# A change to a kernel

A Trainium2 kernel in raw Bass. Each change is traced through the code before it is run; then its result is given, and at the end why.

## The inputs

From the reference program:

~~~python
D_MODEL = 2048
BATCH = 1
SEQ = 256
DEPTH = 1
CONV_DIM = D_MODEL
CONV_WIDTH = 3
GDN_K_HEADS = 16
GDN_V_HEADS = 32
GDN_K_DIM = D_MODEL // GDN_K_HEADS
GDN_V_DIM = D_MODEL // GDN_V_HEADS
GDN_QK_WIDTH = GDN_K_HEADS * GDN_K_DIM
GDN_V_WIDTH = GDN_V_HEADS * GDN_V_DIM
GDN_CONV_WIDTH = 4
GDN_CHUNK = 64
FOX_HEADS = 16
FOX_DIM = D_MODEL // FOX_HEADS
FOX_WIDTH = FOX_HEADS * FOX_DIM
Q_BLOCK = 128
D_FF = 4 * D_MODEL
LN_EPS = 1e-5
NORM_EPS = 1e-6
DEEPNORM_ALPHA = (2 * DEPTH) ** 0.25
DEEPNORM_BETA = (8 * DEPTH) ** -0.25
SPLIT_SIZES = (CONV_DIM, CONV_DIM, CONV_DIM,
               GDN_QK_WIDTH, GDN_QK_WIDTH, GDN_V_WIDTH, GDN_V_WIDTH,
               GDN_V_HEADS, GDN_V_HEADS,
               FOX_WIDTH, FOX_WIDTH, FOX_WIDTH, FOX_HEADS,
               D_MODEL, D_MODEL, D_MODEL)
IN_WIDTH = sum(SPLIT_SIZES)
kernel_name = 'hybrid_conv_gdn_fox_gated_merge_deepnorm_adaln'
~~~

The reference program's inputs, by name, type and shape:

~~~text
x: float32 [1, 256, 2048]
c: float32 [1, 2048]
w_ada: float32 [1, 2048, 12288]
b_ada: float32 [1, 12288]
w_in: float32 [1, 2048, 26704]
conv_w: float32 [1, 3, 2048]
gdn_conv_w: float32 [1, 4, 6144]
gdn_a_log: float32 [1, 32]
gdn_dt_bias: float32 [1, 32]
gdn_norm_w: float32 [1, 64]
fox_f_bias: float32 [1, 16]
w_branch_a: float32 [1, 2048, 2048]
w_branch_b: float32 [1, 2048, 2048]
w_branch_c: float32 [1, 2048, 2048]
w_o: float32 [1, 2048, 2048]
ln1_g: float32 [1, 2048]
ln1_b: float32 [1, 2048]
w_ff1: float32 [1, 2048, 8192]
w_ff2: float32 [1, 8192, 2048]
ln2_g: float32 [1, 2048]
ln2_b: float32 [1, 2048]
~~~

## The kernel

This version passes the check below. Parts that the changes do not touch are left out, as marked.

~~~python
import concourse.bass as bass
from concourse import mybir
from contextlib import ExitStack
import math
F32 = mybir.dt.float32
F32R = mybir.dt.float32r
ALU = mybir.AluOpType
ACT = mybir.ActivationFunctionType
P = 128
S = 256
MT = S // P
D = 2048
KT = D // P
NC = 512
NCH = D // NC
BPC = NC // P
UK = 2
UPJ = KT // UK
RAWS = 4
PARTS = 4
LEAD = 3
U2 = 4
DFF = 4 * D
# ... lines 24 to 32 left out
TAPS_A, TAPS_G = 3, 4
LN_EPS, NORM_EPS = 1e-5, 1e-6
LOG_TERMS = 8
ALPHA = 2.0 ** 0.25
BIG = 1e30
NMOD = 6 * NCH
NMOD_FIRST = 2 * NCH
# ... lines 40 to 51 left out
MODS = 2
MMODS = NMOD - NMOD_FIRST - MODS * NCH
MAIN_RAW = MAIN_UNITS + MODS * UPJ
MOD_AFTER = (5, 7, 9, 11, 13, 15, 18, 21, 45, 47, 49, 51, 53, 55, 57, 60)
MERGES = 3 * NCH
MERGE_UNITS = MERGES * 2 * UPJ
# ... lines 58 to 60 left out
R_MERGE = R_MAIN + NCH * MAIN_RAW
R_OUT = R_MERGE + MERGE_UNITS + MMODS * UPJ
R_FF = R_OUT + NCH * UPJ
J_MERGE = NCH * len(MAIN_JOBS)
J_OUT = J_MERGE + 3 * NCH * 2
J_FF = J_OUT + NCH
FFQ = DFF // D
FF_JOBS = 2 * NCH
# ... lines 69 to 71 left out
AT_W, AT_D = (86, 91), (88, 93)
AT_Y, AT_Z, AT_X, AT_O = (95, 102), (96, 103), (98, 105), (99, 106)
AT_KS, AT_FK = 100, 108
# ... lines 75 to 80 stand in the diff
        g, half = divmod(n, 2)
        for m in range(UPJ):
            if half == 0 and g and m == UPJ // 2:
# ... lines 84 to 103 left out
def plain_place(u):
# ... lines 105 to 107 left out
        self.sem, self.per, self.made = sem, per, 0
    def value(self, i, k):
        return i * self.per + k
class Order:
    def __init__(self, eng, sem):
        self.eng, self.sem, self.base, self.i, self.pad, self.n, self.last = eng, sem, 0, 0, 0, 0, None
    def begin(self, i, pad):
        self.i, self.pad, self.n, self.last = i, pad, 0, None
    def do(self, ins, sig=None, k=None):
        if sig is None:
            self.n += 1
            ins.then_inc(self.sem, 1)
            self.last = (self.sem, self.i * self.pad + (self.base + self.n))
        else:
            sig.made += 1
            ins.then_inc(sig.sem, 1)
            self.last = (sig.sem, sig.value(self.i, k))
    def do_count(self, ins, sem, value):
        ins.then_inc(sem, 1)
        self.last = (sem, value)
    def after(self):
        if self.last is not None:
            self.eng.wait_ge(self.last[0], self.last[1])
            self.last = None
    def end(self, passes=1):
        assert self.n <= self.pad, (self.n, self.pad)
        self.after()
        if self.n:
            self.eng.wait_ge(self.sem, self.i * self.pad + (self.base + self.n))
        if self.pad > self.n:
            self.eng.sem_inc(self.sem, self.pad - self.n)
        self.base += passes * self.pad
        self.i = 0
def layer_program(nc, x, c, w_ada, b_ada, w_in, conv_w, gdn_conv_w, gdn_a_log, gdn_dt_bias,
# ... lines 142 to 144 left out
    with ctx:
# ... lines 146 to 157 left out
        w_hi = sb("w_hi", [P, PARTS, UK, NC], F32R)
        w_lo = sb("w_lo", [P, PARTS, UK, NC], F32R)
        u_hi = sb("u_hi", [P, KT, S], F32R)
        u_lo = sb("u_lo", [P, KT, S], F32R)
# ... lines 162 to 169 left out
        FQ = sb("FQ", [P, BPC, S])
        FK = sb("FK", [P, BPC, S])
# ... lines 172 to 174 left out
        TT = sb("TT", [P, KPC, QH, P])
# ... lines 176 to 184 left out
        VB = [VC[:, h, :].rearrange("p (t r c) -> p t r c", t=MT, r=2) for h in range(KPC)]
# ... lines 186 to 214 left out
        cur_cwa = sb("cur_cwa", [P, TAPS_A, BPC])
        eps_b = sb("eps_b", [P, 3])
# ... lines 217 to 239 left out
        z_hi = sb("z_hi", [P, KT, S], F32R, at=tmp_at)
        z_lo = sb("z_lo", [P, KT, S], F32R, at=tmp_at + 16384)
        merged = sb("merged", [P, MT, D], at=tmp_at + 32768)
        sig = sb("sig", [P, MT, NC], at=tmp_at + 49152)
        gated = sb("gated", [P, MT, NC], at=tmp_at + 53248)
        x1 = sb("x1", [P, MT, D], at=y_at)
        xr = sb("xr", [P, MT, D], at=y_at + 16384)
        gate_b = sb("gate_b", [P, D], at=y_at + 32768)
        u2_ring = sb("u2_ring", [P, U2, NC], at=y_at + 32768)
        ln_g = sb("ln_g", [P, D], at=y_at + 40960)
        ln_b = sb("ln_b", [P, D], at=tmp_at + 49152)
        gate2_b = sb("gate2_b", [P, D], at=tmp_at + 32768)
        ff_part = sb("ff_part", [P, MT, NC], at=tmp_at + 32768 + 8192)
        stats = sb("stats", [P, MT, NCH, 6], at=tmp_at + 57344)
        aggr = sb("aggr", [P, MT, 2], at=tmp_at + 57344 + 256)
        rstd = sb("rstd", [P, MT], at=tmp_at + 57344 + 288)
# ... lines 256 to 259 left out
        acc = [ctx.enter_context(nc.psum_tensor(f"acc{p}", [P, MT, NC], F32)) for p in range(2)]
        bank = [ctx.enter_context(nc.psum_tensor(f"bank{p}", [P, NC], F32)) for p in range(4)]
# ... lines 262 to 264 left out
        raw_free, hi_ready, lo_ready, units_used = (
            signal(n) for n in ("raw_free", "hi_ready", "lo_ready", "units_used"))
        acc_free = [signal(f"acc_free{p}") for p in range(2)]
        own = {n: ctx.enter_context(nc.semaphore(f"{n}_order")) for n in ("act", "dve", "pool")}
        met = {n: signal(f"{n}_met") for n in ("pe", "act", "dve", "pool")}
        c_in, x_in, p_in, g_in, ws_in, ln_in, stored, slots_granted, beta_out, beta_in, decay_out = (
            signal(n) for n in ("c_in", "x_in", "p_in", "g_in", "ws_in", "ln_in", "stored", "slots_granted",
# ... lines 272 to 275 left out
        N = {}
        for name, per in dict(
# ... lines 278 to 284 stand in the diff
                d_made=4, decay_made=4, kk_done=4, low_made=4, it_masked=4, tt_zero=1, yn_zero=1,
                inv_made=1, t_turned=2 * len(LEVELS), w_done=4 * len(LEVELS), w_made=4 * len(LEVELS),
                d_done=4 * len(LEVELS), tt_made=4 * len(LEVELS), vb_made=4,
                y_done=4 * MT, yn_made=4 * MT, z_done=4 * MT, r_made=4 * MT, x_done=4 * MT, vn_made=4 * MT,
                vs_made=4, s_made=4, ks_done=4, r1_made=4, qs_made=4, in_done=4 * MT, o0_made=4, o1_made=4,
# ... lines 290 to 296 stand in the diff
                macc_full=1, mcol_full=1, mod_full=1).items():
            N[name] = signal(name, per)
# ... lines 299 to 303 left out
        w_ff1_t = w_ff1[0].rearrange("(k p) n -> p k n", p=P)
# ... lines 305 to 323 left out
        def job_wait(eng, j):
            eng.wait_ge(units_used.sem, j * UPJ + (PARTS + UPJ))
        @block.sync
        def _(sp):
            def load(r, rl, src, k0, col):
                if not isinstance(col, int):
                    col = sp.snap(col)
                if not isinstance(k0, int):
                    k0 = sp.snap(k0)
                sp.wait_ge(raw_free.sem, r + 1)
                if isinstance(r, int) and RAWS <= r < len(FIRST) + RAWS:
                    kind, n, m = FIRST[r - RAWS]
                    if kind == "m":
                        sp.wait_ge(N["raw_summed"].sem, n * UPJ + m + 1)
                sp.sem_inc(slots_granted.sem, 1)
                sp.dma_start(raw[:, rl % RAWS, :, :], src[:, bass.ds(k0, UK), bass.ds(col, NC)]
                             ).then_inc(raw_ready[rl % RAWS].sem, 16)
# ... lines 341 to 379 left out
            with sp.Fori(0, NCH // 2) as i:
                for u in range(2 * UPJ):
                    load(i * (2 * UPJ) + (R_OUT + u), u, w_o_t, UK * (u % UPJ), i * (2 * NC) + u // UPJ * NC)
            with sp.Fori(0, FFQ) as q:
                for j in range(FF_JOBS):
                    for u in range(UPJ):
                        r = q * (FF_JOBS * UPJ) + (R_FF + j * UPJ + u)
                        if j < NCH:
# ... lines 388 to 395 stand in the diff
            sp.wait_ge(stored.sem, 16 * MT)
        @block.gpsimd
        def _(pool):
            o = Order(pool, own["pool"])
            g = nc.gpsimd
            o.begin(0, 60)
            o.do(g.memset(ident[:, :], 0.0))
# ... lines 403 to 463 left out
        def _(act):
            o = Order(act, own["act"])
            a = nc.scalar
            def activate(dst, src, func, name=None, k=None, **kw):
                o.do(a.activation(dst, src, func, **kw), N[name] if name else None, k)
            def hi_unit(n, u, r, rl):
                act.wait_ge(raw_ready[rl % RAWS].sem, r)
                act.wait_ge(units_used.sem, n + 1)
                a.activation(w_hi[:, u % PARTS, :, :], raw[:, rl % RAWS, :, :], ACT.Copy).then_inc(hi_ready.sem, 1)
            def slots(i, units, unit0, raws, raw0, place, count):
                def one():
                    s = count[0]
                    count[0] += 1
                    if s % 2 and s // 2 < units:
                        u = s // 2 + LEAD
                        rl = place(u)
                        hi_unit(i * units + (unit0 + u), u, i * (16 * raws // RAWS) + 16 * ((raw0 + rl) // RAWS + 1), rl)
                def go_on(times=1):
                    for _ in range(times):
                        one()
                return go_on
# ... lines 485 to 495 left out
            act.dma_start(rows[0:TAPS_A * KT, 3, :], conv_w[0].rearrange("w (r p) -> (w r) p", p=P)).then_inc(p_in.sem, 16)
            for at, n, src in ((0, VH, gdn_a_log), (VH, VH, gdn_dt_bias), (2 * VH, FH, fox_f_bias)):
                act.dma_start(gpar[:, at:at + n], src[0].partition_broadcast(P)).then_inc(g_in.sem, 16)
            act.dma_start(norm_w[:, :], gdn_norm_w[0].partition_broadcast(P)).then_inc(g_in.sem, 16)
# ... lines 500 to 524 left out
            for group in range(FIRST_GROUPS):
                act.wait_ge(N["mod_first"].sem, group + 1)
                for g in (2 * group, 2 * group + 1):
                    k = 2 * g
                    activate(uT[:, k, :], uT[:, k, :], ACT.Identity, "u_even", g + 1,
                             scale=mod[:, KT + k:KT + k + 1], bias=mod[:, k:k + 1])
# ... lines 531 to 541 left out
            for i in range(NCH):
# ... lines 543 to 550 left out
                def take_job(i, job, dst, func=ACT.Copy):
                    job_wait(act, i * len(MAIN_JOBS) + job)
                    o.do_count(a.activation(dst, acc[job % 2][:, :, :], func),
                               acc_free[job % 2].sem, i * (len(MAIN_JOBS) // 2) + (job // 2 + 2))
                def take_last(i):
                    act.wait_ge(N["c_turned"].sem, N["c_turned"].value(i, 2))
# ... lines 557 to 566 left out
                def load_decay():
                    for t in range(MT):
                        src = decay_d[t, i * VPC:(i + 1) * VPC, :].rearrange("(h r) c -> h (r c)", r=2)
                        act.dma_start(IT[:, :, 2 * t:2 * t + 2, :].rearrange("p h r c -> p h (r c)"),
                                      src.partition_broadcast(P)).then_inc(decay_in.sem, 16)
# ... lines 572 to 574 left out
                if i:
                    to(1)
                    take_last(i - 1)
                    act.wait_ge(N["c_turned"].sem, N["c_turned"].value(i - 1, 3))
# ... lines 579 to 594 left out
                if i == 0:
# ... lines 596 to 599 left out
                    act.wait_ge(N["beta_turned"].sem, 1)
                    activate(beta_T[0:VH, :, :], bank[0][0:VH, 0:MT * P].rearrange("p (m c) -> p m c", m=MT), ACT.Copy, scale=-1.0)
                    act.wait_ge(N["sums_done"].sem, 1)
# ... lines 603 to 611 left out
                    act.wait_ge(N["decay_left"].sem, 1)
# ... lines 613 to 729 left out
                for f in range(KPC):
                    for t in range(MT):
                        s_ = SC[:, f, t * P:(1 + 2 * t) * P]
                        activate(s_, s_, ACT.Copy, *(("prob_made", 1) if (f, t) == (KPC - 1, MT - 1) else ()),
                                 scale=fmax[:, 1, MT * f + t:MT * f + t + 1])
# ... lines 735 to 742 left out
                wait("c_turned", 1)
# ... lines 744 to 749 left out
                o.end(NCH if i == NCH - 1 else 0)
            o.begin(0, 4)
            take_last(NCH - 1)
            o.end()
            meet(act, "act", 1, o)
# ... lines 755 to 760 stand in the diff
                o.begin(0, 10)
                if b:
                    job_wait(act, J_MERGE + 2 * NCH * b - 1)
                hi_split(z_hi, yT[b], "y_hi", 4 * b + 1)
                o.end()
                o.begin(0, 10)
                for i in range(NCH):
                    g = b * NCH + i
                    while count[0] < g * 4 * UPJ + KT + 1:
                        next_slot()
                    j = J_MERGE + 2 * g
# ... lines 772 to 813 stand in the diff
                next_slot = slots(i, FF_JOBS * UPJ, J_FF * UPJ, FF_JOBS * UPJ, R_FF, plain_place, count)
                if i == 0:
                    for g in range(KT // 2):
# ... lines 817 to 819 left out
                            act.wait_ge(N["u2_lo"].sem, g - U2 + 1)
                        activate(u2(g, 0), bank[k % 4][:, 0:S], ACT.Identity, "u2_even", g + 1,
# ... lines 822 to 827 stand in the diff
                    o.end()
                    o.begin(0, 60)
                for j in range(NCH):
                    while count[0] < (j + 1) * KT:
                        next_slot()
                    job_wait(act, i * FF_JOBS + (J_FF + j))
                    if j:
                        act.wait_ge(N["h_turned"].sem, N["h_turned"].value(i, j))
                    o.do_count(a.activation(stage[:, :, :], acc[j % 2][:, :, :], ACT.Relu),
                               acc_free[j % 2].sem, i * (FF_JOBS // 2) + ((J_FF + j) // 2 + 2))
# ... lines 838 to 840 left out
                    act.wait_ge(N["h_turned"].sem, N["h_turned"].value(i, j + 1))
                    for h in range(2):
# ... lines 843 to 856 stand in the diff
            o = Order(dve, own["dve"])
            v = nc.vector
            def tt(dst, in0, in1, op, name=None, k=None):
                o.do(v.tensor_tensor(dst, in0, in1, op), N[name] if name else None, k)
            def ts(dst, in0, s1, s2, op0, op1=ALU.bypass, name=None, k=None):
                o.do(v.tensor_scalar(dst, in0, s1, s2, op0, op1), N[name] if name else None, k)
            def stt(dst, in0, scalar, in1, op0, op1, name=None, k=None):
                o.do(v.scalar_tensor_tensor(dst, in0, scalar, in1, op0, op1), N[name] if name else None, k)
            def copy(dst, src, name=None, k=None):
                o.do(v.tensor_copy(dst, src), N[name] if name else None, k)
            def lo_unit(n, u, rl):
                dve.wait_ge(hi_ready.sem, n + 1)
                dve.wait_ge(units_used.sem, n + 1)
                v.tensor_tensor(w_lo[:, u % PARTS, :, :], raw[:, rl % RAWS, :, :], w_hi[:, u % PARTS, :, :],
                                ALU.subtract).then_inc(lo_ready.sem, 1)
                dve.wait_ge(lo_ready.sem, n + 1)
# ... lines 873 to 885 left out
            def slots(i, units, unit0, raws, raw0, place, count):
                def one():
                    s = count[0]
                    count[0] += 1
                    if s % 2 and s // 2 < units:
                        u = s // 2 + LEAD
                        rl = place(u)
                        lo_unit(i * units + (unit0 + u), u, rl)
                        m = mod_after(u) if place is raw_place and u < MAIN_UNITS else None
                        if place is merge_place:
                            m = merge_mod_after(u)
                            if m is not None:
                                n = m // UPJ
                                if m % UPJ == 0 and n >= 2:
                                    dve.wait_ge(N["mcol_full"].sem, n - 1)
                                rl += 1
                                mod_unit(m % UPJ, 16 * ((raw0 + rl) // RAWS + 1), rl, macc[:, n % 2, :])
                                if m % UPJ == UPJ - 1:
                                    dve.sem_inc(N["macc_full"].sem, 1)
                        elif m is not None:
                            n = m // UPJ
                            if m % UPJ == 0 and (i or n >= 2):
                                dve.wait_ge(N["mcol_done"].sem, N["mcol_done"].value(i, n - 1))
                            rl += 1
                            mod_unit(m % UPJ, i * (16 * raws // RAWS) + 16 * ((raw0 + rl) // RAWS + 1), rl, macc[:, n % 2, :])
                            if m % UPJ == UPJ - 1:
                                dve.sem_inc(N["macc_ready"].sem, 1)
                def go_on(times=1):
                    for _ in range(times):
                        one()
                return go_on
# ... lines 917 to 964 left out
            for i in range(NCH):
# ... lines 966 to 997 left out
                def small_sums():
                    dve.wait_ge(N["sums_in"].sem, 1)
# ... lines 1000 to 1013 left out
                def taps(dst, srcs, w, ntap, sig_name, sig_k, between=0, first=0):
                    for n in range(first, ntap):
                        o.after()
                        for b in range(BPC):
                            tap = ntap - 1 - n
                            last = n == ntap - 1 and b == BPC - 1
                            args = (sig_name, sig_k) if last else (None, None)
                            if n == 0:
                                ts(dst[:, b, :], srcs(b), w(b, tap), None, ALU.mult, name=args[0], k=args[1])
                            else:
                                stt(dst[:, b, n:S], srcs(b)[:, 0:S - n], w(b, tap), dst[:, b, n:S], ALU.mult, ALU.add, *args)
                        next_slot(between)
# ... lines 1026 to 1031 left out
                def make_ya(i, count):
                    dve.wait_ge(N["c_turned"].sem, N["c_turned"].value(i, 3))
# ... lines 1034 to 1051 left out
                def take_heads():
                    dve.wait_ge(N["heads_made"].sem, 1)
# ... lines 1054 to 1130 left out
                for n, l in enumerate(LEVELS):
# ... lines 1132 to 1139 left out
                    for h in range(KPC):
                        wait("d_done", 4 * n + h + 1)
                        dst = second_halves(TT[:, h, :, :], l)
# ... lines 1143 to 1147 left out
                for t in range(MT):
                    to(AT_Z[t] + 1)
                    for h in range(KPC):
                        wait("z_done", 4 * t + h + 1)
                        for r in range(2):
                            dst = VB[h][low_rows, t, r, :]
                            stt(dst, bank[h][low_rows, r_cols(3 * P, r)], cur[low_rows, 2, t, 2 * h + r:2 * h + r + 1], dst,
                                ALU.mult, ALU.add, *(("r_made", 4 * t + h + 1) if r else ()))
                    if t == 0:
# ... lines 1157 to 1162 left out
                        for h in range(KPC):
                            wait("ks_done", h + 1)
                            for r in range(2):
                                dst = VB[h][:, 1, r, :]
# ... lines 1167 to 1211 left out
                for h in range(2):
                    for q in range(2):
                        copy(yT[2][:, bass.ds(i * BPC + 2 * h + q, 1), :].rearrange("p a b -> p (a b)"), bank[2 * h + q][:, 0:S],
                             *(("yc_made", 1) if (h, q) == (1, 1) else ()))
                to(AT_CH + 1)
                wait("cc_made", 1)
                wait("c_turned", 2)
                o.after()
# ... lines 1220 to 1226 stand in the diff
            make_ya(NCH - 1, NCH)
            o.end()
            meet(dve, "dve", 1, o)
            o.begin(0, 160)
            count = [0]
            next_slot = slots(0, MERGE_UNITS, J_MERGE * UPJ, 0, R_MERGE, merge_place, count)
            def merge_to(slot):
                while count[0] < slot:
                    next_slot()
                    n, at = divmod(count[0] - 6, MERGE_COLUMNS)
                    if at == 0 and 0 < n <= MMODS or count[0] == MERGE_UNITS * UK:
                        n = n - 1 if at == 0 else MMODS - 1
# ... lines 1239 to 1250 stand in the diff
                    dve.wait_ge(acc_free[0].sem, j // 2 + 2)
                    mg = merged[:, :, i * NC:(i + 1) * NC]
                    if b:
                        o.do_count(v.tensor_tensor(gated[:, :, :], sig[:, :, :], acc[1][:, :, :], ALU.mult), acc_free[1].sem, j // 2 + 2)
                        o.after()
                        o.do_count(v.tensor_tensor(mg, mg, gated[:, :, :], ALU.add), N["merged_made"].sem, g + 1)
                    else:
                        o.do_count(v.tensor_tensor(mg, sig[:, :, :], acc[1][:, :, :], ALU.mult), acc_free[1].sem, j // 2 + 2)
# ... lines 1259 to 1268 stand in the diff
            ts(scale2, scale2, 1.0, None, ALU.add)
            o.after()
            tt(lnc[:, :, :], lnc[:, :, :], scale2.unsqueeze(1).broadcast_to([P, 2, KT]), ALU.mult)
            o.after()
            tt(lnc[:, 1, :], lnc[:, 1, :], mod[:, 3 * KT:4 * KT], ALU.add)
            o.after()
            ts(ln_g[:, :], ln_g[:, :], ALPHA, None, ALU.mult)
# ... lines 1276 to 1309 stand in the diff
            for i in range(FFQ):
                if i:
                    o.begin(i, 20)
                count = [0]
                next_slot = slots(i, FF_JOBS * UPJ, J_FF * UPJ, FF_JOBS * UPJ, R_FF, plain_place, count)
                if i == 0:
                    for g in range(KT // 2):
                        k = 2 * g + 1
                        dve.wait_ge(N["xhat_turned"].sem, k + 1)
                        if g >= U2:
                            dve.wait_ge(N["u2_lo"].sem, g - U2 + 1)
# ... lines 1321 to 1326 stand in the diff
                    o.after()
                    for n in range(2 * NCH):
                        next_slot(2)
                        cols = slice(n // 2 * NC, (n // 2 + 1) * NC)
                        if n % 2 == 0:
                            tt(xr[:, :, cols], x1[:, :, cols], ln_g[:, cols].unsqueeze(1).broadcast_to([P, MT, NC]), ALU.mult)
# ... lines 1333 to 1338 left out
                for j in range(NCH):
                    while count[0] < (j + 1) * KT:
# ... lines 1341 to 1343 left out
                    dve.wait_ge(N["h_hi"].sem, N["h_hi"].value(i, j + 1))
                    for h in range(2):
# ... lines 1346 to 1351 stand in the diff
                    cols = slice((j - NCH) * NC, (j - NCH + 1) * NC)
                    gb = gate2_b[:, cols].unsqueeze(1).broadcast_to([P, MT, NC])
                    o.after()
                    o.do_count(v.tensor_tensor(ff_part[:, :, :], acc[j % 2][:, :, :], gb, ALU.mult), acc_free[j % 2].sem,
                               i * (FF_JOBS // 2) + ((J_FF + j) // 2 + 2))
                    o.after()
                    tt(xr[:, :, cols], xr[:, :, cols], ff_part[:, :, :], ALU.add)
# ... lines 1359 to 1369 stand in the diff
            o.after()
        @block.tensor
        def _(pe):
            t_ = nc.tensor
            def mm(dst, lhsT, rhs, start=True, stop=True):
                return t_.matmul(dst, lhsT, rhs, start=start, stop=stop)
            def turn(dst, src):
                return t_.transpose(dst, src, ident[:, :])
            def k_tile(n, u, q, dst, j, left):
                k = UK * (u % UPJ) + q
                hi, lo = left
                if q == 0:
                    pe.wait_ge(lo_ready.sem, n + 1)
                if k == 0:
                    pe.wait_ge(acc_free[dst].sem, j)
                sl = u % PARTS
                for m in range(MT):
                    ms = slice(m * P, (m + 1) * P)
                    mm(acc[dst][:, m, :], hi[:, k, ms], w_hi[:, sl, q, :], k == 0, False)
                    mm(acc[dst][:, m, :], hi[:, k, ms], w_lo[:, sl, q, :], False, False)
# ... lines 1390 to 1395 stand in the diff
                    count[0] += 1
                    if s < 2 * units:
                        job = s // KT
                        k_tile(i * units + (unit0 + s // 2), s // 2, s % 2, job % 2,
                               i * (units // UPJ // 2) + (unit0 // UPJ + job) // 2 + 1, left(job, s))
                def go_on(times=1):
                    for _ in range(times):
                        one()
                return go_on
            pe.sem_inc(units_used.sem, PARTS)
            pe.sem_inc(acc_free[0].sem, 1)
            pe.sem_inc(acc_free[1].sem, 1)
# ... lines 1408 to 1425 left out
            def first_unit(n, m):
# ... lines 1427 to 1431 left out
                mm(acc[1][0:1, n % 2, :], c_act[:, k:k + 1], raw[:, r % RAWS, 1, :], m == 0, m == UPJ - 1).then_inc(N["raw_summed"].sem, 1)
# ... lines 1433 to 1475 left out
            def small_sums():
                pe.wait_ge(N["logs_made"].sem, 1)
                pe.wait_ge(N["beta_made"].sem, 1)
                for m in range(MT):
                    last = turn(bank[0][0:VH, m * P:(m + 1) * P], heads[:, 2, m, :])
                last.then_inc(N["beta_turned"].sem, 1)
# ... lines 1482 to 1488 left out
                mm(bank[1][:, at + FH:at + 2 * FH], upper[:, :], sm2[:, 1, 2 * VH:NSM], False, True).then_inc(N["sums_done"].sem, 1)
            for i in range(NCH):
# ... lines 1491 to 1494 left out
                def wait_taken(i, job):
                    pe.wait_ge(acc_free[job % 2].sem, i * (len(MAIN_JOBS) // 2) + (job // 2 + 2))
# ... lines 1497 to 1519 left out
                if i:
                    pe.wait_ge(N["ya_made"].sem, i)
# ... lines 1522 to 1524 left out
                if i:
                    pe.wait_ge(N["ch_made"].sem, i)
# ... lines 1527 to 1628 left out
                for h in range(KPC):
                    wait("s_made", h + 1)
                    wait("o0_made", h + 1)
                    mm(bank[h][:, 3 * P:4 * P], KC[:, h, P:2 * P], ST[h]).then_inc(N["ks_done"].sem, 1)
# ... lines 1633 to 1688 left out
            def merge_left(job, s):
                if job % 2 == 0:
                    return u_hi, u_lo
# ... lines 1692 to 1699 stand in the diff
                    pe.wait_ge(N["mod_full"].sem, n - 3)
                for b in range(BPC):
# ... lines 1702 to 1717 stand in the diff
                        pe.wait_ge(N["gate_made"].sem, NCH)
                    for b in range(BPC):
# ... lines 1720 to 1732 stand in the diff
                pe.wait_ge(N["xhat_made"].sem, k // BPC + 1)
                if k >= 4:
                    pe.wait_ge(N["u2_odd" if k % 2 else "u2_even"].sem, k // 2 - 1)
                for m in range(MT):
                    last = turn(bank[k % 4][:, m * P:(m + 1) * P], x1[:, m, k * P:(k + 1) * P])
# ... lines 1738 to 1740 left out
            for i in range(FFQ):
                count = [0]
                def ff_left(job, s):
                    if i == 0 and job == 0 and s % 2 == 0:
                        pe.wait_ge(N["u2_lo"].sem, s // 2 + 1)
                    if job < NCH:
                        return u_hi, u_lo
                    if job == NCH and s % 2 == 0:
                        pe.wait_ge(N["h_lo"].sem, N["h_lo"].value(i, (s - NCH * KT) // 2 + 1))
                    return z_hi, z_lo
                next_slot = slots(i, FF_JOBS * UPJ, J_FF * UPJ, count, ff_left)
                if i == 0:
                    for k in range(6, KT):
# ... lines 1754 to 1759 stand in the diff
                        next_slot(2)
                        pe.wait_ge(N["squared"].sem, N["squared"].value(i, j + 1))
                        for b in range(BPC):
                            for m in range(MT):
                                last = turn(bank[2 * (j % 2) + b // 2][:, (b % 2) * S + m * P:(b % 2) * S + (m + 1) * P],
# ... lines 1765 to 1781 left out
~~~

## The check

Each version is built for the chip and then run in the instruction-level simulator with its race detector on. The run must end, and the outputs must be finite and agree with the reference within bounds. A version can fail by a data race, a semaphore race, a deadlock, NaN or inf, wrong values, a read of memory that it has not written, or a refusal by the build. The simulator fills memory that was never written with NaN and refuses most reads of bytes that still belong to an earlier tile.

## Change 1, to the kernel above

~~~diff
--- before.py
+++ after.py
@@ -75,6 +75,7 @@
 AT_SCORES, AT_YB, AT_PROB, AT_YC, AT_CC, AT_CH = 114, 122, 132, 136, 139, 146
 SLOTS = 2 * MAIN_UNITS
 BETA_UNIT = 24
+AT_HALF = NCH * KT - PARTS * UK
 AT_SMALL, AT_SUMS = KT + 1, 36
 def first_units():
     for n in range(NMOD_FIRST):
@@ -278,7 +279,7 @@
                 ident_made=1, masks_made=1, c_turned_in=1, c_made=1, x_turned=1, x_copied=1, rows_turned=1, rows_in=1,
                 macc_first=1, mcol_first=1, mod_first=1, raw_summed=1, row_in=1, u_even=1, u_odd=1,
                 u_hi_made=1, u_lo_made=1, small_done=1, small_in=1, small_neg=1, small_exp=1, small_sp=1, logs_made=1,
-                beta_made=1, beta_turned=1, sums_done=1, sums_in=1, decay_left=1, heads_made=1, ln_var=1, ln_rstd=1, out_made=1,
+                beta_made=1, beta_turned=1, sums_done=1, sums_in=1, decay_left=1, heads_made=1, ln_var=1, ln_root=1, half_done=1, out_made=1,
                 macc_ready=MODS, mcol_done=MODS, mod_made=MODS,
                 turned=3, taps_in=1, tap_made=3, conv_made=3, silu_made=3, sq_made=1, ssq_done=1, rn_made=1, qk_made=1,
                 tok_done=2, k_tok_in=1, v_tok_in=1,
@@ -290,7 +291,7 @@
                 osq_made=MT, rms_in=1, rms_out=1, rms_used=1, yb_tok=MT, yb_turned=1, yb_made=1,
                 f_turned=2, f_made=2, cum_done=1, bias_made=1, scores_done=1, fmax_made=1,
                 scored=1, fexp_made=1, finv_made=1, prob_made=1, prob_turned=1, probT_made=1, yc_done=1, yc_made=1,
-                c_turned=3, cc_made=1, ch_made=1, conv3_made=1, ya_made=1,
+                c_turned=3, cc_made=1, ch_made=1, ya_made=1,
                 y_hi=1, y_lo=1, z_turned=1, z_hi_made=1, z_lo_made=1, gate_done=1, gate_made=1,
                 merged_made=1, xhat_made=1, xhat_turned=1, u2_even=1, u2_odd=1, u2_hi=1, u2_lo=1,
                 base_made=1, squared=NCH, h_turned=NCH, h_hi=NCH, h_lo=UPJ,
@@ -388,8 +389,6 @@
                             load(r, u, w_ff1_t, UK * u, q * D + j * NC)
                         else:
                             load(r, u, w_ff2_t, q * KT + UK * u, (j - NCH) * NC)
-            for u in range(LEAD):
-                load(R_FF + FFQ * FF_JOBS * UPJ + u, u, w_ff1_t, UK * u, 0)
             for m in range(MT):
                 sp.wait_ge(N["out_made"].sem, m + 1)
                 sp.dma_start(out[0, m * P:(m + 1) * P, :], x1[:, m, :]).then_inc(stored.sem, 16)
@@ -755,6 +754,9 @@
             def hi_split(dst, src, name, first):
                 for n in range(4):
                     activate(dst[:, 4 * n:4 * n + 4, :], src[:, 4 * n:4 * n + 4, :], ACT.Copy, name, first + n)
+            def take_merged(n):
+                act.wait_ge(N["z_turned"].sem, n + 1)
+                activate(u_hi[:, 2 * n:2 * n + 2, :], bank[n % 4][:, :].rearrange("p (a b) -> p a b", a=2), ACT.Copy, "z_hi_made", n + 1)
             count = [0]
             next_slot = slots(0, MERGE_UNITS, J_MERGE * UPJ, 0, R_MERGE, merge_place, count)
             for b in range(3):
@@ -772,42 +774,53 @@
                     job_wait(act, j)
                     act.wait_ge(acc_free[1].sem, j // 2 + 1)
                     o.do_count(a.activation(sig[:, :, :], acc[0][:, :, :], ACT.Sigmoid), acc_free[0].sem, j // 2 + 2)
+                    if g == MERGES - 1:
+                        for n in range(6):
+                            while count[0] < g * 4 * UPJ + KT + 2 * n + 3:
+                                next_slot()
+                            take_merged(n)
                     while count[0] < (g + 1) * 4 * UPJ:
                         next_slot()
                 o.end()
             act.wait_ge(N["y_lo"].sem, 3 * 4)
             act.dma_start(x1[:, :, :], x[0].rearrange("(m p) n -> p m n", p=P)).then_inc(ln_in.sem, 16)
             act.dma_start(ln_g[:, :], ln1_g[0].partition_broadcast(P)).then_inc(ln_in.sem, 16)
-            o.begin(0, 40)
-            for n in range(8):
-                act.wait_ge(N["z_turned"].sem, n + 1)
-                activate(z_hi[:, 2 * n:2 * n + 2, :], bank[n % 4][:, :].rearrange("p (a b) -> p a b", a=2), ACT.Copy, "z_hi_made", n + 1)
+            o.begin(0, 100)
+            count = [0]
+            next_slot = slots(0, NCH * UPJ, J_OUT * UPJ, 0, R_OUT, plain_place, count)
+            def out_to(slot):
+                while count[0] < slot:
+                    next_slot()
+            out_to(5)
+            for n in (6, 7):
+                take_merged(n)
             act.wait_ge(N["merged_made"].sem, 3 * NCH)
             act.dma_start(ln_b[:, :], ln1_b[0].partition_broadcast(P)).then_inc(ln_in.sem, 16)
-            def gate_rows(which, dst):
-                for n in range(NCH):
+            out_to(9)
+            def gate_rows(which, dst, first):
+                for n in (first, first + 1):
                     act.wait_ge(N["gate_done"].sem, which * NCH + n + 1)
                     activate(dst[:, n * NC:(n + 1) * NC], bank[n][:, :], ACT.Copy, "gate_made", which * NCH + n + 1)
-            gate_rows(0, gate_b)
-            o.end()
-            with act.Fori(0, NCH // 2) as i:
-                count = [0]
-                next_slot = slots(i, 2 * UPJ, J_OUT * UPJ, 2 * UPJ, R_OUT, plain_place, count)
-                while count[0] < 4 * UPJ:
-                    next_slot()
-            def ln_scale(which):
-                act.wait_ge(N["ln_var"].sem, (which + 1) * MT)
-                activate(rstd[:, :], aggr[:, :, 1], ACT.Ln, bias=eps_b[:, 2:3])
-                o.after()
-                activate(rstd[:, :], rstd[:, :], ACT.Exp, "ln_rstd", which + 1, scale=-0.5)
-            o.begin(0, 60)
-            gate_rows(1, gate2_b)
-            ln_scale(0)
+            gate_rows(0, gate_b, 0)
+            gate_rows(0, gate_b, 2)
+            out_to(AT_HALF + 2)
+            def root(which, m):
+                act.wait_ge(N["ln_var"].sem, which * MT + m + 1)
+                activate(rstd[:, m:m + 1], aggr[:, m, 1:2], ACT.Sqrt, "ln_root", which * MT + m + 1, bias=eps_b[:, 2:3])
+            root(0, 0)
+            gate_rows(1, gate2_b, 0)
+            root(0, 1)
+            gate_rows(1, gate2_b, 2)
+            out_to(AT_HALF + 4)
             def make_hi(g):
                 act.wait_ge(N["u2_even"].sem, g + 1)
                 act.wait_ge(N["u2_odd"].sem, g + 1)
                 activate(u_hi[:, 2 * g:2 * g + 2, :], u2(g, 2), ACT.Copy, "u2_hi", g + 1)
             for i in range(FFQ):
+                if i == 1:
+                    act.wait_ge(N["base_made"].sem, 1)
+                    act.dma_start(ln_g[:, :], ln2_g[0].partition_broadcast(P)).then_inc(ln_in.sem, 16)
+                    act.dma_start(ln_b[:, :], ln2_b[0].partition_broadcast(P)).then_inc(ln_in.sem, 16)
                 if i:
                     o.begin(i, 60)
                 count = [0]
@@ -822,6 +835,8 @@
                                  scale=lnc[:, 0, k:k + 1], bias=lnc[:, 1, k:k + 1])
                         if g:
                             make_hi(g - 1)
+                        if 0 < g <= 2:
+                            out_to(AT_HALF + 2 * g + 4)
                         if g >= 2:
                             next_slot(2)
                     make_hi(KT // 2 - 1)
@@ -843,14 +858,12 @@
                         activate(z_hi[:, 4 * j + 2 * h:4 * j + 2 * h + 2, :],
                                  bank[2 * (j % 2) + h][:, :].rearrange("p (a b) -> p a b", a=2), ACT.Copy,
                                  *(("h_hi", j + 1) if h else ()))
-                while count[0] < FF_JOBS * KT:
+                while count[0] < FF_JOBS * KT - (2 * LEAD if i == FFQ - 1 else 0):
                     next_slot()
                 o.end(FFQ if i == FFQ - 1 else 0)
-            act.wait_ge(N["base_made"].sem, 1)
-            act.dma_start(ln_g[:, :], ln2_g[0].partition_broadcast(P)).then_inc(ln_in.sem, 16)
-            act.dma_start(ln_b[:, :], ln2_b[0].partition_broadcast(P)).then_inc(ln_in.sem, 16)
-            o.begin(0, 20)
-            ln_scale(1)
+            o.begin(0, 8)
+            for m in range(MT):
+                root(1, m)
             o.end()
         @block.vector
         def _(dve):
@@ -1220,7 +1233,7 @@
                 for h in range(2):
                     c2 = FQ[:, 2 * h:2 * h + 2, :].rearrange("p a b -> p (a b)")
                     tt(c2, c2, bank[2 + h][:, :], ALU.mult, *(("ch_made", 1) if h else ()))
-                taps(FK, lambda b: FQ[:, b, :], lambda b, tap: cur_cwa[:, tap, b:b + 1], TAPS_A, "conv3_made", 1)
+                taps(FK, lambda b: FQ[:, b, :], lambda b, tap: cur_cwa[:, tap, b:b + 1], TAPS_A, None, None)
                 to(SLOTS)
                 o.end(NCH if i == NCH - 1 else 0)
             o.begin(0, 4)
@@ -1239,12 +1252,20 @@
                         k = (NMOD - MMODS + n) * BPC
                         dve.wait_ge(N["mcol_full"].sem, n + 1)
                         tt(mod[:, k:k + BPC], bank[n % 4][:, 0:BPC], bada[:, k:k + BPC], ALU.add, "mod_full", n + 1)
+            def lower_merged(n):
+                dve.wait_ge(N["z_hi_made"].sem, n + 1)
+                tt(u_lo[:, 2 * n:2 * n + 2, :].rearrange("p a b -> p (a b)"), bank[n % 4][:, :],
+                   u_hi[:, 2 * n:2 * n + 2, :].rearrange("p a b -> p (a b)"), ALU.subtract, "z_lo_made", n + 1)
             for b in range(3):
                 for n in range(4):
                     dve.wait_ge(N["y_hi"].sem, 4 * b + n + 1)
                     tt(z_lo[:, 4 * n:4 * n + 4, :], yT[b][:, 4 * n:4 * n + 4, :], z_hi[:, 4 * n:4 * n + 4, :], ALU.subtract, "y_lo", 4 * b + n + 1)
                 for i in range(NCH):
                     g = b * NCH + i
+                    if g == MERGES - 1:
+                        for n in range(6):
+                            merge_to(g * 4 * UPJ + KT + 2 * n + 4)
+                            lower_merged(n)
                     merge_to((g + 1) * 4 * UPJ)
                     j = J_MERGE + 2 * g
                     job_wait(dve, j + 1)
@@ -1259,10 +1280,15 @@
                         o.after()
                         dve.sem_inc(N["merged_made"].sem, 1)
             o.end()
-            for n in range(8):
-                dve.wait_ge(N["z_hi_made"].sem, n + 1)
-                tt(z_lo[:, 2 * n:2 * n + 2, :].rearrange("p a b -> p (a b)"), bank[n % 4][:, :],
-                   z_hi[:, 2 * n:2 * n + 2, :].rearrange("p a b -> p (a b)"), ALU.subtract, "z_lo_made", n + 1)
+            count = [0]
+            next_slot = slots(0, NCH * UPJ, J_OUT * UPJ, 0, R_OUT, plain_place, count)
+            def out_to(slot):
+                while count[0] < slot:
+                    next_slot()
+            out_to(5)
+            for n in (6, 7):
+                lower_merged(n)
+            out_to(9)
             dve.wait_ge(ln_in.sem, 16 * 3)
             o.begin(0, 8)
             scale2 = mod[:, 4 * KT:5 * KT]
@@ -1276,34 +1302,46 @@
             ts(ln_b[:, :], ln_b[:, :], ALPHA, None, ALU.mult)
             o.end()
             dve.wait_ge(N["gate_made"].sem, NCH)
-            with dve.Fori(0, NCH // 2) as i:
-                o.begin(i, 8)
-                count = [0]
-                next_slot = slots(i, 2 * UPJ, J_OUT * UPJ, 2 * UPJ, R_OUT, plain_place, count)
-                for j in range(2):
-                    while count[0] < (j + 1) * KT:
-                        next_slot()
-                    job_wait(dve, i * 2 + (J_OUT + j))
-                    cols = bass.ds(i * (2 * NC) + j * NC, NC)
-                    gb = gate_b[:, cols].unsqueeze(1).broadcast_to([P, MT, NC])
-                    o.do_count(v.tensor_tensor(xr[:, :, cols], acc[j][:, :, :], gb, ALU.mult), acc_free[j].sem, i + (J_OUT // 2 + 2))
-                    o.after()
-                    stt(xr[:, :, cols], x1[:, :, cols], ALPHA, xr[:, :, cols], ALU.mult, ALU.add)
-                    o.after()
-                    for m in range(MT):
-                        o.do(v.bn_stats(stats[:, m, bass.ds(i * 2 + j, 1), :].rearrange("p a b -> p (a b)"), xr[:, m, cols]))
-                    o.after()
-                o.end(NCH // 2)
-            o.begin(0, 60)
-            def ln_statistics(which):
+            o.begin(0, 200)
+            def normalise(which, m, cols):
+                o.do(v.bn_stats(stats[:, m, NCH - 1, :], xr[:, m, cols]))
+                o.after()
+                o.do(v.bn_aggr(aggr[:, m, :], stats[:, m, :, :].rearrange("p a b -> p (a b)")), N["ln_var"], which * MT + m + 1)
+                dve.wait_ge(N["ln_root"].sem, which * MT + m + 1)
+                o.do(v.reciprocal(rstd[:, m:m + 1], rstd[:, m:m + 1]))
+                o.after()
+            def xhat(m, n):
+                ts(x1[:, m, n * NC:(n + 1) * NC], xr[:, m, n * NC:(n + 1) * NC], aggr[:, m, 0:1], rstd[:, m:m + 1],
+                   ALU.subtract, ALU.mult, *(("xhat_made", n + 1) if m else ()))
+            for j in range(NCH - 1):
+                out_to((j + 1) * KT)
+                job_wait(dve, J_OUT + j)
+                cols = slice(j * NC, (j + 1) * NC)
+                gb = gate_b[:, cols].unsqueeze(1).broadcast_to([P, MT, NC])
+                o.do_count(v.tensor_tensor(xr[:, :, cols], acc[j % 2][:, :, :], gb, ALU.mult), acc_free[j % 2].sem, j // 2 + J_OUT // 2 + 2)
+                o.after()
+                stt(xr[:, :, cols], x1[:, :, cols], ALPHA, xr[:, :, cols], ALU.mult, ALU.add)
+                o.after()
                 for m in range(MT):
-                    o.do(v.bn_aggr(aggr[:, m, :], stats[:, m, :, :].rearrange("p a b -> p (a b)")), N["ln_var"], which * MT + m + 1)
-                dve.wait_ge(N["ln_rstd"].sem, which + 1)
-            ln_statistics(0)
-            for n in range(NCH):
-                for m in range(MT):
-                    ts(x1[:, m, n * NC:(n + 1) * NC], xr[:, m, n * NC:(n + 1) * NC], aggr[:, m, 0:1], rstd[:, m:m + 1],
-                       ALU.subtract, ALU.mult, *(("xhat_made", n + 1) if m else ()))
+                    o.do(v.bn_stats(stats[:, m, j, :], xr[:, m, cols]))
+                o.after()
+            out_to(AT_HALF + 2)
+            cols = slice((NCH - 1) * NC, NCH * NC)
+            for m in range(MT):
+                if m:
+                    job_wait(dve, J_OUT + NCH - 1)
+                    o.do_count(v.tensor_tensor(xr[:, m, cols], acc[1][:, m, :], gate_b[:, cols], ALU.mult), acc_free[1].sem,
+                               (NCH - 1) // 2 + J_OUT // 2 + 2)
+                else:
+                    dve.wait_ge(N["half_done"].sem, 1)
+                    tt(xr[:, m, cols], acc[1][:, m, :], gate_b[:, cols], ALU.mult)
+                o.after()
+                stt(xr[:, m, cols], x1[:, m, cols], ALPHA, xr[:, m, cols], ALU.mult, ALU.add)
+                o.after()
+                normalise(0, m, cols)
+                for n in range(2 if m else NCH):
+                    xhat(m, n)
+            out_to(AT_HALF + 4)
             def make_lo(g):
                 dve.wait_ge(N["u2_hi"].sem, g + 1)
                 tt(u_lo[:, 2 * g:2 * g + 2, :], u2(g, 2), u_hi[:, 2 * g:2 * g + 2, :], ALU.subtract, "u2_lo", g + 1)
@@ -1321,6 +1359,9 @@
                         ts(u2(g, 1), bank[k % 4][:, 0:S], lnc[:, 0, k:k + 1], lnc[:, 1, k:k + 1], ALU.mult, ALU.add, name="u2_odd", k=g + 1)
                         if g:
                             make_lo(g - 1)
+                        if 0 < g <= 2:
+                            xhat(1, g + 1)
+                            out_to(AT_HALF + 2 * g + 4)
                         if g >= 2:
                             next_slot(2)
                     make_lo(KT // 2 - 1)
@@ -1346,6 +1387,8 @@
                         tt(z_lo[:, 4 * j + 2 * h:4 * j + 2 * h + 2, :].rearrange("p a b -> p (a b)"), bank[2 * (j % 2) + h][:, :],
                            z_hi[:, 4 * j + 2 * h:4 * j + 2 * h + 2, :].rearrange("p a b -> p (a b)"), ALU.subtract, "h_lo", 2 * j + h + 1)
                 for j in range(NCH, FF_JOBS):
+                    if i == FFQ - 1 and j == FF_JOBS - 1:
+                        break
                     while count[0] < (j + 1) * KT:
                         next_slot()
                     job_wait(dve, i * FF_JOBS + (J_FF + j))
@@ -1359,11 +1402,23 @@
                     o.after()
                     for m in range(MT):
                         o.do(v.bn_stats(stats[:, m, j - NCH, :], xr[:, m, cols]))
+                if i == FFQ - 1:
+                    while count[0] < FF_JOBS * KT - 2 * LEAD:
+                        next_slot()
                 o.end(FFQ if i == FFQ - 1 else 0)
             o.begin(0, 60)
-            ln_statistics(1)
             dve.wait_ge(ln_in.sem, 16 * 5)
+            cols = slice((NCH - 1) * NC, NCH * NC)
             for m in range(MT):
+                if m:
+                    job_wait(dve, J_FF + FFQ * FF_JOBS - 1)
+                else:
+                    dve.wait_ge(N["half_done"].sem, 2)
+                tt(ff_part[:, m, :], acc[1][:, m, :], gate2_b[:, cols], ALU.mult)
+                o.after()
+                tt(xr[:, m, cols], xr[:, m, cols], ff_part[:, m, :], ALU.add)
+                o.after()
+                normalise(1, m, cols)
                 stt(xr[:, m, :], xr[:, m, :], aggr[:, m, 0:1], ln_g[:, :], ALU.subtract, ALU.mult)
                 o.after()
                 stt(x1[:, m, :], xr[:, m, :], rstd[:, m:m + 1], ln_b[:, :], ALU.mult, ALU.add, "out_made", m + 1)
@@ -1390,6 +1445,23 @@
                     last = mm(acc[dst][:, m, :], lo[:, k, ms], w_hi[:, sl, q, :], False, k == KT - 1)
                 if q == UK - 1:
                     last.then_inc(units_used.sem, 1)
+            def last_units(n, dst, left):
+                hi, lo = left
+                for m in range(MT):
+                    ms = slice(m * P, (m + 1) * P)
+                    for v in range(PARTS):
+                        if m == 0:
+                            pe.wait_ge(lo_ready.sem, n + v + 1)
+                        sl = (n + v) % PARTS
+                        for q in range(UK):
+                            k = KT + (v - PARTS) * UK + q
+                            mm(acc[dst][:, m, :], hi[:, k, ms], w_hi[:, sl, q, :], False, False)
+                            mm(acc[dst][:, m, :], hi[:, k, ms], w_lo[:, sl, q, :], False, False)
+                            last = mm(acc[dst][:, m, :], lo[:, k, ms], w_hi[:, sl, q, :], False, k == KT - 1)
+                        if m == MT - 1:
+                            last.then_inc(units_used.sem, 1)
+                    if m == 0:
+                        last.then_inc(N["half_done"].sem, 1)
             def slots(i, units, unit0, count, left):
                 def one():
                     s = count[0]
@@ -1692,8 +1764,23 @@
                 if s % 4 == 0:
                     pe.wait_ge(N["y_lo"].sem, 4 * (job // (2 * NCH)) + s % KT // 4 + 1)
                 return z_hi, z_lo
+            def turn_merged(n):
+                pe.wait_ge(N["merged_made"].sem, 2 * NCH + n // 2 + 1)
+                if n >= 4:
+                    pe.wait_ge(N["z_lo_made"].sem, n - 3)
+                for q in range(2):
+                    k = 2 * n + q
+                    for m in range(MT):
+                        last = turn(bank[n % 4][:, q * S + m * P:q * S + (m + 1) * P], merged[:, m, k * P:(k + 1) * P])
+                last.then_inc(N["z_turned"].sem, 1)
             next_slot = slots(0, MERGE_UNITS, J_MERGE * UPJ, count, merge_left)
             for n in range(MMODS):
+                if n == MMODS - 1:
+                    pe.wait_ge(N["mod_full"].sem, n)
+                    for t in range(6):
+                        next_slot((MERGES - 1) * 4 * UPJ + KT + 2 * t + 2 - count[0])
+                        turn_merged(t)
+                    pe.wait_ge(N["z_lo_made"].sem, 4)
                 next_slot(min((n + 1) * MERGE_COLUMNS + 4, MERGE_UNITS * UK - 2) - count[0])
                 pe.wait_ge(N["macc_full"].sem, n + 1)
                 if n >= 4:
@@ -1702,16 +1789,6 @@
                     last = mm(bank[n % 4][:, b:b + 1], macc[:, n % 2, b * P:(b + 1) * P], ones[:, 0:1])
                 last.then_inc(N["mcol_full"].sem, 1)
             next_slot(MERGE_UNITS * UK - count[0])
-            pe.wait_ge(N["mod_full"].sem, MMODS)
-            for n in range(8):
-                pe.wait_ge(N["merged_made"].sem, 2 * NCH + n // 2 + 1)
-                if n >= 4:
-                    pe.wait_ge(N["z_lo_made"].sem, n - 3)
-                for q in range(2):
-                    k = 2 * n + q
-                    for m in range(MT):
-                        last = turn(bank[n % 4][:, q * S + m * P:q * S + (m + 1) * P], merged[:, m, k * P:(k + 1) * P])
-                last.then_inc(N["z_turned"].sem, 1)
             def gate_rows(which, at):
                 for n in range(NCH):
                     if which:
@@ -1720,13 +1797,21 @@
                         k = at + n * BPC + b
                         last = mm(bank[n][:, b * P:(b + 1) * P], mod[:, k:k + 1].broadcast_to([P, P]), ident[:, :])
                     last.then_inc(N["gate_done"].sem, 1)
+            count = [0]
+            def out_left(job, s):
+                if job == 0 and s % 2 == 0:
+                    pe.wait_ge(N["z_lo_made"].sem, s // 2 + 1)
+                return u_hi, u_lo
+            next_slot = slots(0, NCH * UPJ, J_OUT * UPJ, count, out_left)
+            next_slot(4)
+            pe.wait_ge(N["mod_full"].sem, MMODS)
+            for n in (6, 7):
+                turn_merged(n)
+            next_slot(4)
             pe.wait_ge(N["z_lo_made"].sem, 8)
             gate_rows(0, 2 * KT)
-            with pe.Fori(0, NCH // 2) as i:
-                count = [0]
-                next_slot = slots(i, 2 * UPJ, J_OUT * UPJ, count, lambda job, s: (z_hi, z_lo))
-                for _ in range(4 * UPJ):
-                    next_slot()
+            next_slot(AT_HALF - count[0])
+            last_units((J_OUT + NCH) * UPJ - PARTS, 1, (u_hi, u_lo))
             gate_rows(1, 5 * KT)
             pe.wait_ge(N["gate_made"].sem, 2 * NCH)
             def turn_xhat(k):
@@ -1754,6 +1839,10 @@
                         next_slot()
                         turn_xhat(k)
                 for j in range(FF_JOBS):
+                    if i == FFQ - 1 and j == FF_JOBS - 1:
+                        next_slot(FF_JOBS * KT - PARTS * UK - count[0])
+                        last_units((J_FF + FFQ * FF_JOBS) * UPJ - PARTS, 1, (z_hi, z_lo))
+                        break
                     while count[0] < (j + 1) * KT:
                         next_slot()
                     if j < NCH:
~~~

### Trace

1. The hunks in order.
   - `AT_HALF = NCH*KT - PARTS*UK` = 64 - 8 = 56.
   - `ln_rstd` becomes `ln_root`, `half_done` is added and `conv3_made` dropped.
   - SP loses the LEAD trailing loads.
   - ACT: `take_merged` writes `u_hi` from `bank[n%4]`. The out projection is unrolled with a local `out_to`. `gate_rows` is split in pairs, `root` uses Sqrt per m, and the ln2 loads move to i == 1. `out_to` is called inside the FF loop at g = 1, 2, and the final slots stop 2*LEAD early.
   - DVE: `lower_merged` writes `u_lo`. Out jobs are unrolled, with `normalise` and `xhat` per half, `out_to` again inside the FF loop, and the last FF job split.
   - PE: `last_units`, `turn_merged` and `out_left` are added, with u_hi/u_lo as the left operand, and the last FF job is split.

2. Can `take_merged` overwrite `u_hi` while a merge job reads it? Job 22 (u operands) covers slots 352..367 and job 23 reads z. PE issues `turn_merged(0)` at count 370. The Trainium skill (TensorE page) says matmuls complete in program order, so `z_turned` follows job 22. ACT has also passed `job_wait(act, j)`. `u_lo` is written only after `z_hi_made`. Both writes are ordered.

3. Do the turns reuse a busy bank? At n = 7 PE waits `mod_full` 7, so earlier columns are read. t = 4, 5 wait `z_lo_made` 1, 2. Column 7 uses bank 3 after `z_lo_made` 4. Turns 6, 7 use banks 2, 3 after `mod_full` 8 and `z_lo_made` 3, 4. Merged columns for t = 5 are 1280..1535, needing `merged_made` 11, which is the wait made.

4. Does the interleave stall? DVE `lower_merged(0)` comes at count 372. Slot 371 is unit 188, which needs unit 184 used, that is PE count 370, reached before turn 0. ACT takes turn 0 at count 371, then does slot 371 on the way to 373. For n = 5, DVE slot 381 is unit 193 and needs unit 189, PE count 380; reached. The value of `MERGE_COLUMNS` is in left-out lines; 8 columns over 384 slots suggest 48. Then DVE reaches 342 by slot 341, unit 173, needing unit 169, which PE at 340 has used. No cycle shows.

5. Out start. PE does slots 0..3 behind `z_lo_made` 1, 2, then turns 6, 7. DVE `out_to(5)` covers slots 1, 3: relative units 3, 4, which need the last merge unit and out unit 0. `out_to(9)` covers units 5, 6 and needs units 1, 2, supplied by PE's second `next_slot(4)` at the latest. These fit.

6. `last_units` in the out projection. k_tile runs through slot 55, unit 27. ACT and DVE `out_to(58)` make unit 31 at slot 57 (28 + 3), needing unit 27. All four weight slots are then resident; k = 8 + 2v + q runs 8..15. `start` is False and k = 0 of job 3 already opened both banks. DVE reads `acc[1][:,0,:]` after `half_done` while PE writes `acc[1][:,1,:]`, each 2048 bytes, so different banks. `units_used` rises only in the m = 1 sweep, and DVE waits `job_wait` before m = 1.

7. Normalisation. `bn_aggr` signals `ln_var`; ACT Sqrt waits it, then signals `ln_root`; reciprocal follows and `o.after()` closes it before `xhat`. `gate_b` shares bytes with `u2_ring`. Its last read precedes `xhat_made`, which precedes any turn and u2 write. Both `root` calls add the `eps_b` column that the old Ln used.

8. Now the tail of the out slots. After m = 1 both engines call `out_to(AT_HALF + 4)` = 60, covering slot 59: out-relative unit 32, which is FF unit 0. Slots 61 and 63 would supply FF units 1 and 2. They are left to `out_to(AT_HALF + 2*g + 4)` at g = 1 and 2, targets 62 and 64. Which `count` do these calls see?

9. `out_to` is
   `def out_to(slot): while count[0] < slot: next_slot()`
   with no bound defaults. Python looks up `count` and `next_slot` in the enclosing engine function at call time. Both are rebound in that same function before the g loop: `count = [0]` and `next_slot = slots(i, FF_JOBS * UPJ, J_FF * UPJ, ...)`. A Python for loop makes no scope. At g = 1 the FF count is 0, since `next_slot(2)` starts only at g = 2. So `out_to(62)` runs FF slots 0..61, not out slots 60, 61. This holds on ACT and on DVE.

10. Following FF-relative numbers from there. Before the call `hi_ready` and `lo_ready` stand at 1 (unit 0 made). FF slot 1 gives u = 0 + LEAD = 3, so units 1 and 2 are skipped.
   - DVE at g = 1: `make_lo(0)`, `xhat(1,2)`, then `lo_unit` for unit 3: `dve.wait_ge(hi_ready.sem, n + 1)` needs relative 4.
   - ACT at g = 1: unit 3 raises `hi_ready` to 2. Unit 4 needs unit 0 used. PE runs slots 0 and 1 with `lo_ready` 1 and `u2_lo` 1, both present, so unit 0 is used; `hi_ready` becomes 3 once the raw load is in. Unit 5 needs unit 1 used.
   - PE slot 2: `pe.wait_ge(lo_ready.sem, n + 1)` for unit 1 needs `lo_ready` 2.

11. Does anything else raise those counts? `lo_ready` rises only in DVE's `lo_unit`, which sits on `hi_ready` 4. `hi_ready` rises only in ACT's `hi_unit`, now at 3 and waiting for PE to use unit 1. PE waits for `lo_ready` 2. The cycle is ACT to PE to DVE to ACT, and no schedule breaks it. PE's turns k = 0..7 need `xhat_made` at most 2, given before the stall, so even the best progress ends here. If a raw load were late, ACT would only stop sooner.

12. Could a race precede it? ACT's unit 3 writes `w_hi` slot 3 after all out units are used. Unit 4 writes slot 0 after unit 0 is used. The DVE half of unit 3 never starts. No unordered access appears.

13. Remaining places. FF end: slot 121 is unit 63, needing unit 59, PE count 120; the halt at 122 matches the removed loads. The ln2 loads wait `base_made`, and `ln_in` totals 5 transfers. Stats column 3 of the last pass is written in `normalise`. The `o.end` on DVE that closes the 200 pad lies in left-out lines. These would hold if reached.

14. Weighing: one fault, certain on every schedule. The rebound `count` and `next_slot` make `out_to` skip FF units 1 and 2 and run far ahead, so ACT, DVE and PE are expected to stop waiting on each other at the start of the first FF pass.

Verdict before the run: it deadlocks (chance of passing: 4 in 100).

### Result

The version deadlocked.

~~~text
DeadlockException: Deadlock detected!
simulate(): machine quiescent with 5 timeline(s) still parked — deadlock:
  Core 0: SP waits for DVE, DVE waits for ACT, ACT waits for SP.
  The program has branches, so an instruction said to be still to come may never run.
  Core 0: SP is stuck at I-2525 (EventSemaphore, just before kernel.py:340): raw_free (Sem104) is 741 and must be >= 742. DVE I-12430 (EventSemaphore, just before kernel.py:883) would add 1, but comes 2 instructions after I-12427, where DVE is stuck; 252 more instructions would add to it.
  Core 0: DVE is stuck at I-12427 (EventSemaphore, just before kernel.py:883): hi_ready (Sem105) is 547 and must be >= 548. ACT I-5946 (Activation, kernel.py:471) would add 1, but comes 1 instruction after I-5945, where ACT is stuck; 250 more instructions would add to it.
  Core 0: ACT is stuck at I-5945 (EventSemaphore, just before kernel.py:471): raw_ready1 (Sem101) is 2960 and must be >= 2976. SP I-2494 (DMACopy, kernel.py:340) adds 16 on each pass of its loop, and SP is stuck in that loop at I-2525; 15 more instructions would add to it.
  Core 0: PL is stuck at I-26821 (EventSemaphore): barrier_Pool_Activation_PE_DVE_SP_gather (Sem96) is 0 and must be >= 4. SP I-26818 (Drain, just after kernel.py:394) would add 1, but comes 240 instructions after I-2525, where SP is stuck; 3 more instructions would add to it.
  ... the rest is left out
~~~

## Trying a fix

Steps 9 and 10 found it: `out_to` uses the rebound `count`. DVE's `hi_ready` 548 is likely FF unit 3. ACT's `raw_ready1` 2976, likely unit 5, waits for SP, whose `raw_free` 742 waits for DVE. The cycle closes through SP, before PE's.

~~~diff
--- before.py
+++ after.py
@@ -789,5 +789,5 @@
             count = [0]
             next_slot = slots(0, NCH * UPJ, J_OUT * UPJ, 0, R_OUT, plain_place, count)
-            def out_to(slot):
+            def out_to(slot, count=count, next_slot=next_slot):
                 while count[0] < slot:
                     next_slot()
@@ -1283,5 +1283,5 @@
             count = [0]
             next_slot = slots(0, NCH * UPJ, J_OUT * UPJ, 0, R_OUT, plain_place, count)
-            def out_to(slot):
+            def out_to(slot, count=count, next_slot=next_slot):
                 while count[0] < slot:
                     next_slot()
~~~

The defaults bind the out projection's counter and function on ACT and DVE. Targets 62 and 64 then make FF units 1 and 2, and FF slot 1 follows with unit 3, so the unit order is whole. No count or byte changes. PE's turns for k = 8 and 12 get their `xhat_made` at g = 1 and 2. The remaining risk is a fault in the FF tail or the left-out lines that the stall hid. Chance of passing: 85 in 100.

The patched version passed the check.

The pass confirms the cause and the binding: the patch cures the fault, adds no wait beyond those of the two units that it restores, and gives up nothing of the change. It was not run on a chip, and neither hunk was tested alone. The unit numbers marked "likely" rest on left-out lines. "No count or byte changes" is false of counts: `hi_ready` and `lo_ready` each gain two increments, for FF units 1 and 2. `merge_to` has the same form, but its printed calls come before the rebinding, so it needs no mending.

## Why change 1 failed

The rule is Python's: a free name in a function is looked up when the function is called. Before the change the out projection had no helper: each loop read `count` and `next_slot` directly and ended before the FF pass rebound them. A chip would hang too (not run), because these are the program's own semaphore waits and no remaining increment can meet them.

The trace in hindsight. The forecast of a deadlock was right, and steps 8 and 9 decided it.

Step 11 is false in "waiting for PE to use unit 1". `hi_unit` waits for `raw_ready` first, and ACT is stuck there: 2960 against 2976.

Also false in step 11 is "The cycle is ACT to PE to DVE to ACT". The reported cycle is SP, DVE, ACT. The raw that ACT awaits cannot arrive until `raw_free` gains one more count, and DVE's next free comes only after its stuck wait. Step 14 repeats this with "ACT, DVE and PE".

"PE waits for `lo_ready` 2" in step 11 is false as well. At slot 2 `left(job, s)` runs before the body of `k_tile`, so the wait in `ff_left` for `u2_lo` 2 comes first. DVE makes that count in `make_lo(1)` at g = 2, which it never reaches. The printed part of the message does not show where PE stands.

The relative `hi_ready` of 3 agrees with the message if FF unit 0 is n = 544, which rests on left-out lines: 547 - 544.

Step 4 guessed 48 for `MERGE_COLUMNS`, and step 13 left the DVE `o.end` to unseen lines. The pass of the patched version shows that neither place fails the check.

To carry over. When a helper such as `out_to` is called after later code rebinds `count` and `next_slot` in the same function, check which objects it reads at the call. Then follow the raw-buffer wait in `hi_unit` before the `units_used` wait to name the cycle.
